# A change to a kernel

A Trainium2 kernel in raw Bass. Each change is traced through the code before it is run; then its result is given, and at the end why.

## The inputs

From the reference program:

~~~python
D_MODEL = 1024
BATCH = 1
SEQ = 512
DEPTH = 2
HEAD_DIM = 64
FOX_HEADS = 8
NSA_HEADS = 8
NSA_KV_HEADS = 2
NSA_GROUP = NSA_HEADS // NSA_KV_HEADS
CMP_BLOCK = 32
CMP_STRIDE = 16
CMP_HIDDEN = 4 * HEAD_DIM
SEL_BLOCK = 64
SEL_TOPK = 16
WINDOW = 512
Q_BLOCK = 128
ROPE_THETA = 500000.0
ROPE_DIM = HEAD_DIM // 4
D_FF = 4 * D_MODEL
RMS_EPS = 1e-6
FORGET_BIAS_INIT = 3.0
FORCE_SCORE = 1e6
NEG_BIG = -1e30
FOX_W = FOX_HEADS * HEAD_DIM
NSA_W = NSA_HEADS * HEAD_DIM
KV_W = NSA_KV_HEADS * HEAD_DIM
SPLITS = (FOX_W, FOX_W, FOX_W, FOX_HEADS, NSA_W, 6 * KV_W, 3 * NSA_HEADS, D_MODEL, D_MODEL)
D_IN = sum(SPLITS)
GRID_W = 64
ROPE_THETA_2 = 10000.0
EPS = 1e-6
PLE_DIM = 256
MLA_HEADS = 8
MLA_Q_LORA = 256
MLA_KV_LORA = 128
MLA_NOPE = 64
MLA_ROPE = 32
MLA_V = 64
GLA_HEADS = 4
GLA_DK = 64
GLA_DV = 128
GLA_GATE_RANK = 16
GLA_GATE_NORM = 16.0
GLA_CHUNK = 64
GQA_HEADS = 16
GQA_KV_HEADS = 4
GQA_HEAD_DIM = 64
N_EXPERTS = 16
EC_CAPACITY_FACTOR = 2
EXPERT_FF = 1024
def setup_inputs(seed=0):
    out = dict(first_inputs(seed))
    for name, value in second_inputs(seed + 1).items():
        if name != "x":
            out[name + "_2"] = value
    return out
def setup_inputs(seed=0):
    import zlib
    import numpy as np
    out = dict(_drawn_inputs(seed))
    spreads = {}
    factors = {'norm_mix': 5.205,
     'b_forget': 3.276,
     'cmp_pos': 8.0,
     'cmp_b1': 8.0,
     'cmp_b2': 6.051,
     'norm_mlp': 3.282,
     'mla_q_norm_2': 8.0,
     'mla_kv_norm_2': 8.0,
     'gla_gate_b_fwd_2': 8.0,
     'gla_gate_w_bwd_2': 3.178,
     'gla_gate_b_bwd_2': 8.0,
     'gla_norm_2': 8.0,
     'gqa_q_norm_2': 8.0,
     'gqa_k_norm_2': 8.0,
     'ple_gate_b_2': 8.0}
    for name, (base, spread) in spreads.items():
        noise = np.random.default_rng([zlib.crc32(name.encode()), seed]).standard_normal(out[name].shape)
        drawn = base * np.exp(spread * noise) if base else spread * noise
        out[name] = __import__('jax').numpy.asarray(drawn.astype(out[name].dtype))
    for name, factor in factors.items():
        out[name] = (out[name] * factor).astype(out[name].dtype)
    return out
~~~

## The kernel

This version passes the check below. Parts that the changes do not touch are left out, as marked.

~~~python
from contextlib import ExitStack, contextmanager
import numpy as np
import concourse.bass as bass
from concourse import mybir
F32 = mybir.dt.float32
F32R = mybir.dt.float32r
U32 = mybir.dt.uint32
ALU = mybir.AluOpType
ACT = mybir.ActivationFunctionType
AX = mybir.AxisListType
P = 128
T = 512
TT = T // P
D = 1024
DC = D // P
BANK = 512
NB = 8
RING = 4
SLOT = 2048
SPLITS = 2
EPS = 1e-6
NEG = -1e30
HD = 64
# ... lines 24 to 34 left out
NE = 16
CAP = 2 * T // NE
# ... lines 37 to 43 left out
    def __init__(self, eng, sem, base=0):
        self.eng, self.sem, self.n = eng, sem, base
# ... lines 46 to 65 left out
        self.hi, self.lo = hi, lo
    def __getitem__(self, key):
        return Pair(self.hi[key], self.lo[key])
def pair(nc, ctx, name, shape):
    return Pair(*(ctx.enter_context(nc.sbuf_tensor(f"{name}_{part}", shape, F32R)) for part in ("hi", "lo")))
def products(stationary, moving):
    return [(stationary.hi, moving.hi), (stationary.hi, moving.lo), (stationary.lo, moving.hi)]
class Ring:
    def __init__(self, nc, ctx):
        self.slots = ctx.enter_context(nc.sbuf_tensor("w_ring", [P, RING, SLOT], F32))
        self.sets = [[ctx.enter_context(nc.semaphore(f"w_ready{a}{s}")) for s in range(RING)] for a in range(2)]
        self.now = 0
    def slot(self, t, kc, n=None):
        return self.slots[:, t % RING, 0:kc * n if n else SLOT].rearrange("p (k n) -> p k n", k=kc)
    def prefetch(self, eng, tiles, n=RING):
# ... lines 81 to 83 left out
def W(dram, kc, c0, n, row0=0):
    return dram[row0:row0 + kc * P, c0:c0 + n].rearrange("(k p) n -> p k n", p=P)
def out(rows, cols, mm, a=None, v=None, behind=0):
    return Names(rows=rows, cols=cols, mm=mm, a=a, v=v, behind=behind)
def tile(kc, n, load, outs, fence=False, raw=False):
    return Names(kc=kc, n=n, load=load, outs=outs, fence=fence, raw=raw)
def flips(C, src, dst, n=DC, loads=()):
    return Names(C=C, src=src, dst=dst, n=n, loads=list(loads), rms=None)
def rms_flips(C, x, gain_dram, h, ring, tables):
    gain, st = tables[:, 0:DC], tables[:, DC:DC + 3 * TT].rearrange("p (a t) -> p a t", a=3)
    tm_rows = ring.slots[:, 2:4, :].rearrange("p a (b n) -> p (a b) n", n=D)
    return Names(C=C, src=lambda i, j: tm_rows[:, i, j * P:(j + 1) * P], dst=h, n=DC,
                 loads=[(gain, gain_dram.rearrange("(j p) -> p j", p=P))], rms=Names(x=x, gain=gain, st=st, rows=tm_rows))
def beside(names, sp, pe, act, dve, pool, sp_after=()):
    return Names(names=names, sp=sp, pe=pe, act=act, dve=dve, pool=pool, sp_after=dict(sp_after))
def gemm(nc, label, ps, ring, tiles, pre=0, nxt=(), lead=None, also=(), side=None, banks=NB):
# ... lines 100 to 116 left out
        done_a = [sum(o.a is not None for o in outs[:k + 1]) for k in range(len(outs))]
        done_v = [sum(o.v is not None for o in outs[:k + 1]) for k in range(len(outs))]
# ... lines 119 to 268 left out
def fm(w, acts, c0, rows, ks, **evac):
    return out(rows, T, [m for j, k in enumerate(ks) for m in products(w[:, j, c0:c0 + rows], acts[:, k, :])], **evac)
def tm(w, acts, i, c0, cols, ks, **evac):
    return out(P, cols, [m for j, k in enumerate(ks) for m in products(acts[:, k, i * P:(i + 1) * P], w[:, j, c0:c0 + cols])], **evac)
def to(dst, eng, scale=1.0, func=ACT.Copy):
    if eng == "A":
        return dict(a=lambda e, p, st: e.activation(dst, p, func, scale=scale))
    return dict(v=lambda e, p, st: e.tensor_scalar(dst, p, scale, None, ALU.mult))
# ... lines 277 to 313 left out
def norm_rows(nc, label, C, x, gain_dram, bias_dram, store=None):
    with ExitStack() as ctx:
        rows = ctx.enter_context(nc.sbuf_tensor(f"{label}_rows", [P, 2, D], F32))
        y = ctx.enter_context(nc.sbuf_tensor(f"{label}_y", [P, TT, D], F32))
        st = ctx.enter_context(nc.sbuf_tensor(f"{label}_st", [P, 5, TT], F32))
# ... lines 319 to 321 left out
        with stage(nc, label, "rows_in summed mean squares std rstd centred done stored") as (block, s):
# ... lines 323 to 335 left out
            def _(act):
                def total(i):
# ... lines 338 to 351 left out
            def _(dve):
# ... lines 353 to 357 left out
                for i in range(TT):
# ... lines 359 to 367 left out
                    else:
                        dve.scalar_tensor_tensor(y[:, i, :], x[:, i, :], col(LESS_MEAN, i), rows[:, 0, :], ALU.add, ALU.mult).then_inc(s.centred, 1)
                        dve.wait_ge(s.centred, i + 1)
                        dve.scalar_tensor_tensor(x[:, i, :], y[:, i, :], col(RSTD, i), rows[:, 1, :], ALU.mult, ALU.add).then_inc(s.done, 1)
S_BANK, T_BANK, O_BANK = 0, 4, 6
LAG = 3
def attention(nc, label, ps, C, groups, kind, oT, ring, nxt, cmp=None, scratch=None):
    units = [(g, i) for g in range(len(groups)) for i in range(TT)]
    nu = len(units)
    def keys(i):
        return {"causal": (i + 1) * P, "full": T}[kind]
# ... lines 379 to 388 left out
    pieces = [1 if c and (g == 0 or closes(g - 1)) else 0 for g, c in enumerate(gr.cmp for gr in groups)]
    mixed_by = [sum(TT + p for p in pieces[:g + 1]) for g in range(len(groups))]
    with ExitStack() as ctx:
        def sb(name, shape):
            return ctx.enter_context(nc.sbuf_tensor(f"{label}_{name}", shape, F32))
        sets = 1 if kind == "causal" else 2
        if cmp:
            probs = ring.slots[:, 2:4, :].rearrange("p a (b c n) -> p (a b) c n", b=2, c=2)
        else:
            probs = sb("probs", [P, LAG + 1, 2, T])
        probsT = sb("probsT", [P, sets, 2, TT, T])
# ... lines 400 to 406 stand in the diff
            def landing(g, i):
                n = keys(i)
                src = ps[:, T_BANK:T_BANK + 2, :].rearrange("p b n -> p (b n)")[:, 0:2 * n]
                return probsT[:, g % sets, :, 0:n // P, i * P:(i + 1) * P], src.rearrange("p (a k q) -> p a k q", a=2, q=P)
            def landed(eng, u):
                if on_act(u):
                    eng.wait_ge(s.copied_a, on_act(u))
                if on_dve(u):
                    eng.wait_ge(s.copied_v, on_dve(u))
# ... lines 416 to 419 left out
            def _(pe):
                def scores(u):
                    g, i = units[u]
                    n = keys(i)
                    if u >= 2:
                        pe.wait_ge(s.exped, 2 * (u - 1))
                    banks = [ps[:, S_BANK + 2 * (u % 2) + a, :] for a in range(2)]
# ... lines 427 to 498 left out
            @block.scalar
            def _(act):
                def exponentials(u):
                    g, i = units[u]
                    n = keys(i)
                    act.wait_ge(s.maxed, u + 1)
                    if u > LAG:
                        act.wait_ge(s.flipped, u - LAG)
                    if u >= 8:
# ... lines 508 to 514 stand in the diff
                        return
                    act.wait_ge(s.flipped, u + 1)
                    if g >= sets:
                        act.wait_ge(s.mixed, mixed_by[g - 1] - (TT - 1 - i) if kind == "causal" else mixed_by[g - 2])
                    act.activation(*landing(g, i), ACT.Copy).then_inc(s.copied_a, 1)
                def keep(g):
                    if closes(g):
                        act.wait_ge(s.mixed, mixed_by[g])
                        act.activation(oT.hi[:, groups[g].chunk, :], ps[:, O_BANK, :], ACT.Copy).then_inc(s.o_hi, 1)
                for step in range(nu + LAG + 2 + TT):
                    if cmp and step == 0:
# ... lines 526 to 532 left out
                    if cmp and step == LAG - 1:
                        act.wait_ge(s.c_flipped, 1)
                        act.activation(pcT[:, 0, :], ps[:, T_BANK, :], ACT.Copy).then_inc(s.c_copied, 1)
# ... lines 536 to 538 left out
            def _(pool):
                if cmp:
                    pool.wait_ge(s.c_inverse, 1)
                    shape = [P, 32, 32]
                    v = pc[:, :, :, :, :].rearrange("p a i r n -> p (a i r) n")
                    pool.tensor_tensor(v, v, c_small[:, 1, :].unsqueeze(2).broadcast_to(shape), ALU.mult).then_inc(s.c_normed, 1)
                for u in range(nu):
                    g, i = units[u]
                    n = keys(i)
                    pool.wait_ge(s.inverse, u + 1)
                    for a in range(2):
                        p = probs[:, u % (LAG + 1), a, 0:n]
                        if groups[g].gate:
                            ins = pool.tensor_scalar(p, p, inv[:, u % 8, a:a + 1], groups[g].gate(a, i), ALU.mult, ALU.mult)
                        else:
                            ins = pool.tensor_scalar(p, p, inv[:, u % 8, a:a + 1], None, ALU.mult)
                    ins.then_inc(s.normed, 1)
            @block.vector
            def _(dve):
                def peaks(u):
# ... lines 559 to 565 stand in the diff
                    if u >= 8:
                        dve.wait_ge(s.normed, u - 7)
                    dve.reciprocal(inv[:, u % 8, :], total[:, u % 8, :]).then_inc(s.inverse, 1)
                def take(u):
                    g, i = units[u]
                    if by_act[u]:
                        return
                    dve.wait_ge(s.flipped, u + 1)
                    if g >= sets:
                        dve.wait_ge(s.mixed, mixed_by[g - 1] - (TT - 1 - i) if kind == "causal" else mixed_by[g - 2])
                    dve.tensor_copy(*landing(g, i)).then_inc(s.copied_v, 1)
                def keep(g):
                    if closes(g):
                        c = groups[g].chunk
                        dve.wait_ge(s.o_hi, chunks_done[g])
                        dve.tensor_tensor(oT.lo[:, c, :], ps[:, O_BANK, :], oT.hi[:, c, :].bitcast(F32), ALU.subtract).then_inc(s.o_done, 1)
                v = pc[:, :, :, :, :].rearrange("p a i r n -> p (a i r) n") if cmp else None
                for step in range(nu + LAG + 2 + TT):
                    if cmp and step == 0:
                        dve.tensor_tensor(cmp.sel[:, :, :], C.ident[:, 0:H1].unsqueeze(2).broadcast_to([P, H1, P]),
                                          C.ident[:, LO:LO + H1].unsqueeze(2).broadcast_to([P, H1, P]), ALU.add).then_inc(s.sel_made, 1)
                        dve.wait_ge(s.c_scored, 1)
                        c_ps = ps[:, 6:8, :].rearrange("p a (j n) -> p (a j) n", n=32)
                        dve.tensor_reduce(c_small[:, 0, :], c_ps, AX.X, ALU.max).then_inc(s.c_max, 1)
                        dve.wait_ge(s.c_max, 1)
                        dve.tensor_tensor(v, c_ps, c_small[:, 0, :].unsqueeze(2).broadcast_to([P, 32, 32]), ALU.subtract).then_inc(s.c_less, 1)
# ... lines 592 to 613 left out
def rope(nc, label, ps, chunks, perm):
    with ExitStack() as ctx:
        tmp = ctx.enter_context(nc.sbuf_tensor(f"{label}_tmp", [P, 4, T], F32))
        with stage(nc, label, "swapped sined cosined added") as (block, s):
# ... lines 618 to 631 left out
            def _(dve):
                for n in range(len(chunks) + 1):
                    if n < len(chunks):
                        x, _, sin = chunks[n]
# ... lines 636 to 648 left out
    act_chain.link(act.activation(t, t, ACT.Exp, scale=-1.0))
    act.activation(t, t, ACT.Ln, bias=1.0).then_inc(dve_ready, 1)
# ... lines 651 to 658 left out
def block1_layer(nc, ps, ring, C, x, I, l):
    with ExitStack() as ctx:
        def sb(name, shape, c=ctx):
            return c.enter_context(nc.sbuf_tensor(name, shape, F32))
        w_in = I["w_in"][l]
# ... lines 664 to 666 left out
        with ExitStack() as c2:
            kvc, qa = sb("kvc", [P, 4, T], c2), sb("qa", [P, 4, T], c2)
            kc2, vc2 = kvc[:, 0:2, :], kvc[:, 2:4, :]
            negc = c2.enter_context(nc.sbuf_tensor("negc", [P, T], F32R))
# ... lines 671 to 684 left out
            def both(dst, ahead):
                def part(e, copy, p):
                    n = 0 if e == "A" else 1
                    copy(dst[0:64, n, :], p[64 * n:64 * n + 64])
                    return copy(dst[64:128, n, 0:T - ahead], p[64 * n:64 * n + 64, ahead:T])
                return dict(a=lambda e, p, st: part("A", lambda o, i: e.activation(o, i, ACT.Copy), p),
                            v=lambda e, p, st: part("V", lambda o, i: e.tensor_copy(o, i), p))
# ... lines 692 to 698 left out
            side = prepare_beside(ps, C, I, fg, g, kvc, negc, (qb, ksd, kwd), sga, sgb, tail, small, small_loads)
# ... lines 700 to 707 left out
            tiles += [gates(dst, COL_GA + 1024 * m + 256 * n, 2 * n) for m, dst in enumerate((sga, sgb)) for n in range(4)]
            kcmp, vcmp = side.kcmp, side.vcmp
            with ExitStack() as c3:
                lead = rms_flips(C, x, I["norm_mix"][l], h, ring, tail)
                with nc.allow_non_contiguous_dma("narrow columns"):
                    gemm(nc, "in", ps, ring, tiles, lead=lead, side=side, banks=PREP_BANKS)
            with ExitStack() as c3:
                sel = c3.enter_context(nc.sbuf_tensor("sel", [P, H1, P], F32R))
                def rows(a):
                    return slice(64 * a, 64 * a + 64)
                groups = []
# ... lines 719 to 731 stand in the diff
        with ExitStack() as c2:
            mixed = pair(nc, c2, "mixed", [P, DC, T])
            mixed_of.append(mixed)
            oT_of.append(h)
            w_out = residual_tiles(I["w_out"][l], mixed, x, 1.0)
            w_out[0].fence = True
            gemm(nc, "wy", ps, ring, y_tiles + w_out, 2)
    with ExitStack() as ctx:
        half = D_FF // 2
        yT = ctx.enter_context(nc.sbuf_tensor("yT", [P, DC, T], F32))
        h, u = pair(nc, ctx, "h2", [P, DC, T]), pair(nc, ctx, "u", [P, half // P, T])
        tmp = ctx.enter_context(nc.sbuf_tensor("relu", [P, 4, T], F32))
        def relu2(j):
            def a(e, p, st):
                if st.k >= 4:
                    e.wait_ge(st.s.evac_v, st.done_v[st.k - 4])
                st.chain.link(e.activation(tmp[:, st.k % 4, :], p, ACT.Relu))
                return e.activation(u.hi[:, j, :], tmp[:, st.k % 4, :], ACT.Square)
            def v(e, p, st):
                t = tmp[:, st.k % 4, :]
                st.chain.link(e.tensor_tensor(t, t, t, ALU.mult))
                return e.tensor_tensor(u.lo[:, j, :], t, u.hi[:, j, :].bitcast(F32), ALU.subtract)
# ... lines 754 to 764 left out
        tiles = up_tiles[0] + down_tiles[0] + up_tiles[1] + down_tiles[1]
        gemm(nc, "mlp", ps, ring, tiles, lead=rms_flips(C, x, I["norm_mlp"][l], h, ring, ctx.enter_context(nc.sbuf_tensor("n2_tables", [P, BANK], F32))))
        unflip_add(nc, "da", ps, C, yT, x)
def mix_tiles(I, l, sga, sgb):
    mixed_of, oT_of = [], []
    def first(j):
        return dict(v=lambda e, p, st: e.tensor_tensor(sga[:, j, :], p, sga[:, j, :], ALU.mult))
    def second(j):
        def v(e, p, st):
            mixed = mixed_of[0]
            st.chain.link(e.tensor_tensor(sgb[:, j, :], p, sgb[:, j, :], ALU.mult))
            e.wait_ge(st.s.evac_v, st.done_v[st.k - 4])
            st.chain.link(e.tensor_tensor(sga[:, j, :], sga[:, j, :], sgb[:, j, :], ALU.add))
            st.chain.link(e.tensor_copy(mixed.hi[:, j, :], sga[:, j, :]))
            return e.tensor_tensor(mixed.lo[:, j, :], sga[:, j, :], mixed.hi[:, j, :].bitcast(F32), ALU.subtract)
        return dict(v=v)
    tiles = [tile(4, 512, lambda slot, name=name, c=c: [(slot, W(I[name][l], 4, 512 * c, 512))],
                  lambda w, m=m, c=c, evac=evac: [out(P, T, [q for k in range(4) for q in products(w[:, k, j * P:(j + 1) * P], oT_of[0][:, 4 * m + k, :])],
                                                      **evac(4 * c + j)) for j in range(4)])
             for c in range(2) for m, (name, evac) in enumerate((("w_o_fox", first), ("w_o_nsa", second)))]
# ... lines 785 to 799 left out
def residual_tiles(w, actT, x, alpha):
    def add(i, n):
        d = x[:, i, 256 * n:256 * n + 256]
        return dict(v=lambda e, p, st: e.scalar_tensor_tensor(d, d, alpha, p, ALU.mult, ALU.add))
    return [tile(DC, 256, lambda slot, n=n: [(slot, W(w, DC, 256 * n, 256))],
                 lambda w, n=n: [tm(w, actT, i, 0, 256, range(DC), **add(i, n)) for i in range(TT)]) for n in range(4)]
def compress_tables(nc, ctx, I, l):
    def sb(name, shape):
        return ctx.enter_context(nc.sbuf_tensor(name, shape, F32))
# ... lines 809 to 821 left out
OUT_NARROW, OUT_BLOCKS, OUT_CMP, OUT_GA, OUT_GB = 6, 8, 29, 33, 41
# ... lines 823 to 827 left out
def prepare_beside(ps, C, I, fg, g, kvc, negc, rotated, sga, sgb, tail, small, small_loads):
    qb, ksd, kwd = rotated
    chunks = [(qb[:, j, :], j) for j in range(4)] + [(d[:, n, :], 4 + m) for m, d in enumerate((ksd, kwd)) for n in range(2)]
    pairs = len(chunks) // 2
    tmp, cos, sin, perm = sga[:, 0:4, :], sga[:, 4, :], sga[:, 5, :], sga[:, 7, 0:P]
    blk = sgb[:, 0:4, :].rearrange("p a n -> p (a n)")[:, 0:64 * N_CMP].rearrange("p (a j n) -> p a j n", a=2, j=16)
    fz, ft, ones = sgb[0:H1, 4, :], sgb[0:H1, 5:7, :], sgb[0:H1, 7, :]
# ... lines 835 to 839 left out
    FLIP_BANK, V_BANK, K_BANK, SWAP_BANK = 7, 7, 6, 6
    shape = [P, 2, 32]
    def sp(sp, s):
        for dst, src in ((cos, I["c_cos1"]), (sin, I["c_sin1"])):
            sp.dma_start(dst, src).then_inc(s.r_tables, 16)
    def load_small(sp, s):
        for dst, src in loads:
            sp.dma_start(dst, src).then_inc(s.small_in, 16)
    def swap_pair(p):
        def go(sp, s):
            for c in (2 * p, 2 * p + 1):
                k = chunks[c][1]
                sp.wait_ge(s.evac_a, s.done_a[k])
                if s.done_v[k]:
                    sp.wait_ge(s.evac_v, s.done_v[k])
            sp.wait_ge(s.r_zeroed, 1)
            if p >= 2:
                sp.wait_ge(s.r_added, 2 * (p - 1))
            for c in (2 * p, 2 * p + 1):
                x = chunks[c][0]
                for r in (0, 64):
                    sp.dma_start(tmp[r:r + 8, c % 4, :], x[r + 8:r + 16]).then_inc(s[f"r_swap{p}"], 16)
                    sp.dma_start(tmp[r + 8:r + 16, c % 4, :], x[r:r + 8]).then_inc(s[f"r_swap{p}"], 16)
        return go
    def rotate(p):
        def go(dve, s):
            dve.wait_ge(s[f"r_swap{p}"], 16 * 8)
            dve.wait_ge(s.r_tables, 32)
            for c in (2 * p, 2 * p + 1):
                dve.tensor_tensor(tmp[:, c % 4, :], tmp[:, c % 4, :], sin, ALU.mult).then_inc(s.r_sined, 1)
            for c in (2 * p, 2 * p + 1):
                x = chunks[c][0]
                dve.wait_ge(s.r_cosined, c + 1)
                dve.wait_ge(s.r_sined, c + 1)
                dve.tensor_tensor(x, x, tmp[:, c % 4, :], ALU.add).then_inc(s.r_added, 1)
        return go
    def pool(pool, s):
        pool.memset(tmp, 0.0).then_inc(s.r_zeroed, 1)
        pool.memset(ones, 1.0).then_inc(s.zeroed, 1)
        pool.memset(negc[:, :].bitcast(F32), 0.0).then_inc(s.zeroed, 1)
        pool.memset(kcmp, 0.0).then_inc(s.zeroed, 1)
        pool.memset(vcmp, 0.0).then_inc(s.zeroed, 1)
        pool.wait_ge(s.r_tables, 32)
        for p in range(pairs):
            pool.wait_ge(s[f"r_swap{p}"], 16 * 8)
            for c in (2 * p, 2 * p + 1):
                x = chunks[c][0]
                pool.tensor_tensor(x, x, cos, ALU.mult).then_inc(s.r_cosined, 1)
# ... lines 888 to 940 left out
        first = g[:, 0, 0:24].rearrange("p (h b) -> p h b", b=3)[:, :, 0]
# ... lines 942 to 962 left out
    side = beside(names, sp, {8: flip_gates, OUT_CMP: blocks_ready, OUT_GA + 1: second_layer, OUT_GA + 4: swap_compressed},
                  {11: forget, 13: open_gates, OUT_GA: rotations_done, OUT_GA + 2: keep_keys, OUT_GB + 4: forget_done},
                  {6: rotate(0), 7: rotate(1), 9: make_blocks, 11: rotate(2), 13: rotate(3), 15: sum_logs, OUT_GA + 3: keep_values, OUT_GA + 7: rotate_keys},
                  pool, {3: load_small, 6: swap_pair(0), 7: swap_pair(1), 8: swap_pair(2), 9: swap_pair(3)})
    side.update(kcmp=kcmp, vcmp=vcmp, h1=h1, blk=blk, b1=b1)
    return side
def sums_norm(nc, label, ps, C, jobs, add, back, ring=None, nxt=()):
    n_jobs, m = len(jobs), back.shape[0]
    with ExitStack() as ctx:
        sq = ctx.enter_context(nc.sbuf_tensor(f"{label}_sq", [P, 4, T], F32))
        r = ctx.enter_context(nc.sbuf_tensor(f"{label}_r", [m, 2, T], F32))
        rs, back_r = pair(nc, ctx, f"{label}_rs", [m, T]), ctx.enter_context(nc.sbuf_tensor(f"{label}_back", [m, n_jobs, P], F32R))
# ... lines 975 to 1011 left out
def gates_and_sums(nc, ps, tables, lr, cum):
    (cum, tot) = cum
    with ExitStack() as ctx:
        def sb(name, shape):
            return ctx.enter_context(nc.sbuf_tensor(name, shape, F32))
# ... lines 1017 to 1050 left out
def gla(nc, ps, ring, C, I, q, k, v, lr, r, og, tables):
    nch = T // GC
    with ExitStack() as ctx:
        def sb(name, shape, dt=F32):
            return ctx.enter_context(nc.sbuf_tensor(name, shape, dt))
# ... lines 1056 to 1085 left out
        st = ring.slots[:, :, :].rearrange("p (a b) (n e) -> p a b n e", a=2, n=nch)
        att = sb("att", [P, 2, 2, 2 * P])
        mask = sb("gmask", [P, 2, 2, 2 * P])
        gn, sg, sm = sb("gnorm", [P, P]), sb("gsq", [P, TT, 512]), sb("gsm", [P, 3, TT, 4])
# ... lines 1090 to 1185 left out
def even_mixer(nc, ps, ring, C, I, x, mixT, og, nxt):
    w_in, w_uq, w_ukv = I["w_in_even_2"][0], I["w_uq_2"][0], I["w_ukv_2"][0]
    E = EVEN
    with ExitStack() as ctx:
        def sb(name, shape, c=ctx):
            return c.enter_context(nc.sbuf_tensor(name, shape, F32))
        gains, add, back = sb("mla_g", [P, 3]), sb("add2", [P, 3, 2]), sb("back2", [2, 3, P])
        perm, cos, sin = sb("perm2", [96, 96]), sb("cos2", [96, T]), sb("sin2", [96, T])
        tables = [(gains[:, 0:2], I["mla_q_norm_2"][0].rearrange("(j p) -> p j", p=P)),
# ... lines 1195 to 1224 left out
        qh, kh, vm = sb("qh", [96, 8, T]), sb("kh", [96, 8, T]), sb("vm", [P, TT, 512])
        with ExitStack() as c2:
# ... lines 1227 to 1235 left out
            sums_norm(nc, "mn", ps, C, [(cq[:, 0, :], gains[:, 0:1]), (cq[:, 1, :], gains[:, 1:2]), (ckv[:, 0, :], gains[:, 2:3])],
                      add, back[:, :, :], ring, tiles)
            split_into(nc, "cs", [(cq[:, j, :] if j < 2 else ckv[:, 0, :], cs[:, j, :], None) for j in range(3)])
            gemm(nc, "uq", ps, ring, tiles, RING)
            rope(nc, "re", ps, [(c, cos, sin) for c in [qh[:, j, :] for j in range(8)] + [kx[:, :]]], perm)
            with stage(nc, "kp", "copied") as (block, s):
                @block.vector
                def _(dve):
                    for j in range(0, 8, 2):
                        dve.tensor_copy(kh[64:96, j, :], kx[64:96, :])
                @block.scalar
                def _(act):
# ... lines 1248 to 1272 stand in the diff
                    return e.activation(dst[64:128, 0, :], p[0:64], ACT.Copy)
                def v(e, p, st):
# ... lines 1275 to 1295 stand in the diff
        return ctx.enter_context(nc.sbuf_tensor(f"{name}{i}", shape, F32))
    rw, lg, aff = sb("rw", [P, DC, NE]), sb("lg", [P, TT, NE]), sb("aff", [P, TT, NE])
    mx, work, top = sb("mx", [P, 3, TT]), sb("work", [NE, 2, T]), sb("top", [NE, 8, 8])
    affT, ones = (pt[0:NE, 2 * m:2 * m + 2, :].rearrange("p t n -> p (t n)") for m in range(2))
    rws = pair(nc, ctx, f"rws{i}", [P, DC, NE])
    tri = [P, TT, NE]
    def sp(sp, s):
        with nc.allow_non_contiguous_dma("16 columns"):
            sp.dma_start(rw[:, :, :], I["router_w_2"][i].rearrange("(k p) n -> p k n", p=P)).then_inc(s.rw_in, 16)
        sp.dma_start(iota[:, :], I["c_iota"]).then_inc(s.iota_in, 16)
        sp.dma_start(pb[:, :], I["ple_gate_b_2"][i].rearrange("(a n) -> a n", a=4)).then_inc(s.pb_in, 16)
        for m in range(AHEAD):
            dst = E.front[:, m, :].rearrange("p (k n) -> p k n", k=2)
            sp.dma_start(dst, expert_rows(E.w1, RING + m)).then_inc(E.ready[m], 16)
        sp.wait_ge(s.placed, 1)
        sp.dma_start(pt[:, :, :], I["p_2"][i, 0].rearrange("(t p) n -> p t n", p=P)).then_inc(s.pt_in, 16)
    def pool(pool, s):
        pool.memset(ones[:, :], 1.0).then_inc(s.ones, 1)
        for t in range(TT):
            pool.wait_ge(s.x_hi, t + 1)
            pool.tensor_tensor(xs.lo[:, t, :], x[:, t, :], xs.hi[:, t, :].bitcast(F32), ALU.subtract).then_inc(s.x_lo, 1)
        pool.wait_ge(s.pos_done, 1)
        pool.tensor_copy(E.pos_now[:, :, :], pos[:, :, 0:2]).then_inc(s.staged, 1)
        pool.tensor_copy(E.aff_now.hi[:, :, :], aff_s.hi[:, :, 0:2]).then_inc(s.staged, 1)
        pool.tensor_copy(E.aff_now.lo[:, :, :], aff_s.lo[:, :, 0:2]).then_inc(s.staged, 1)
# ... lines 1321 to 1353 left out
    def gather_half(b):
        def go(pe, s):
            if b == 0:
                pe.wait_ge(s.selected, 1)
                pe.wait_ge(s.x_lo, TT)
            for j in range(4 * b, 4 * b + 4):
                mm = gather(pe, ps, ROUTE_A, xs, E, j)
            mm.then_inc(s.gathered, 1)
        return go
    def take_half(b):
        def go(act, s):
            act.wait_ge(s.gathered, b + 1)
            take_rows(act, ps, ROUTE_A, E, b).then_inc(s.xe_done, 1)
# ... lines 1367 to 1402 left out
        def go(dve, s):
            c = Chain(dve, s.top, 0 if lo == 0 else 1 + 2 * lo)
            if lo == 0:
                dve.wait_ge(s.aff_flipped, 1)
                c.link(dve.tensor_copy(affT[:, :], ps[0:NE, ROUTE_A, :]))
            for n in range(lo, hi):
                src = work[:, (n - 1) % 2, :] if n else affT[:, :]
                c.link(dve.max(top[:, n, :], src))
                c.link(dve.match_replace(work[:, n % 2, :], top[:, n, :], src, -1.0))
# ... lines 1412 to 1433 left out
AHEAD = 2
# ... lines 1435 to 1439 left out
    shape = [P, TT, 2, CAP]
# ... lines 1441 to 1451 left out
def experts(nc, ps, ring, C, w1, w3, w2, x, xs, iota, pos, aff_s, E, i):
# ... lines 1453 to 1458 left out
    with ExitStack() as ctx:
        def sb(name, shape, dt=F32):
            return ctx.enter_context(nc.sbuf_tensor(f"{name}{i}", shape, dt))
        back = sb("ex_back", [P, RING - AHEAD, SLOT])
        gate, hid, hidT = sb("gate", [P, 2, 512]), sb("hid", [P, 2, 512]), sb("hidT", [P, DC, P])
# ... lines 1464 to 1478 left out
        def first(it):
            return isinstance(it, int) and it == 0
# ... lines 1481 to 1654 left out
        def v(e, p, st):
            g = pg[0][:, t, cols]
            e.wait_ge(st.s.evac_a, st.done_a[4 * TT - 1])
            st.chain.link(e.tensor_tensor(g, p, g, ALU.mult))
            return e.scalar_tensor_tensor(x[:, t, cols], x[:, t, cols], ALPHA, g, ALU.mult, ALU.add)
        return out(P, 512, [m for k in range(2) for m in products(pT[0][:, k, t * P:(t + 1) * P], w[:, k, cols])], v=v)
# ... lines 1661 to 1664 left out
def block2_layer(nc, ps, ring, C, x, I, i):
    late = {n: [] for n in ("xT", "pT", "pb", "pg")}
    ple = ple_tiles(I, i, late["xT"], late["pT"], late["pb"], C, x, late["pg"])
    with ExitStack() as ctx:
# ... lines 1669 to 1673 left out
        else:
            og = ctx.enter_context(nc.sbuf_tensor("og", [P, TT, 512], F32))
            even_mixer(nc, ps, ring, C, I, x, mixT, og, w_o)
            lead = flips(C, lambda i, j: og[:, i, j * P:(j + 1) * P], mixT[:, 4:8, :], 4)
        gemm(nc, f"w_o{i}", ps, ring, w_o, RING, ple, lead)
    norm_rows(nc, f"ln1{i}", C, x, I["ln1_g_2"][i], I["ln1_b_2"][i])
    with ExitStack() as ctx:
        def sb(name, shape, c=ctx):
            return c.enter_context(nc.sbuf_tensor(f"{name}{i}", shape, F32))
# ... lines 1683 to 1687 left out
        E = Names(front=front, xe=xe, sel_now=sel_now, pos_now=pos_now, aff_now=aff_now,
                  ready=[ctx.enter_context(nc.semaphore(f"ex{i}_ready{n}")) for n in range(RING)], w1=I["w1_2"][i])
        with ExitStack() as c2:
# ... lines 1691 to 1694 left out
            side = route_beside(nc, c2, ps, C, x, xT, pt, pT, pb, I, iota, pos, aff_s, xs, E, i)
# ... lines 1696 to 1698 left out
def build(nc, I, result, sizes=None):
    with ExitStack() as ctx:
        def sb(name, shape):
            return ctx.enter_context(nc.sbuf_tensor(name, shape, F32))
        ps = ctx.enter_context(nc.psum_tensor("ps", [P, NB, BANK], F32))
        ring = Ring(nc, ctx)
        x = sb("x", [P, TT, D])
        columns = sb("columns", [P, 32])
        C = Names(ident=sb("ident", [P, P]), ones=sb("ones", [P, P]), cmp_row=columns[:, 0:1], eps=columns[:, 1:2],
                  **{n: ctx.enter_context(nc.sbuf_tensor(n, shape, F32R)) for n, shape in
                     (("ident_r", [P, P]), ("tri_neg", [P, P]), ("cmp_neg", [P, TT, 32]))})
        tri, cmp = ring.slots[:, 0, 0:P], ring.slots[:, 1, 0:P].rearrange("p (t n) -> p t n", t=TT)
# ... lines 1711 to 1736 left out
def constants():
# ... lines 1738 to 1746 left out
    c["c_cos1"], c["c_sin1"] = rope_tables(np.arange(T), inv, head * 2)
    c["c_cosc"], c["c_sinc"] = rope_tables(end, inv, head * 2)
    c["c_perm1"] = swap(P, (0, 64), 8)
    c["c_sin1"] = np.where((q % 64 < 8)[:, None], -c["c_sin1"], c["c_sin1"])
    for n, rot, rows, starts, size in ((2, 32, [16] * 64 + list(range(16)) * 2, (64,), 96), (3, 64, list(range(32)) * 4, (0, 64), P)):
        ax = rot // 2
        base = np.float32(10000.0) ** (-np.arange(0, ax, 2, dtype=np.float32) / np.float32(ax))
        row, col = np.arange(T) // 64, np.arange(T) % 64
        cr, sr = rope_tables(row, base, list(range(len(base))) + [len(base)])
# ... lines 1756 to 1769 stand in the diff
    c["c_gmask"] = np.stack([low.T, low])
    c["c_iota"] = np.tile(np.arange(CAP, dtype=np.float32), (P, 1))
    return {n: np.ascontiguousarray(a, dtype=np.float32) for n, a in c.items()}
def kernel(**inputs):
    import concourse.bacc as bacc
    from concourse.bass_utils import run_bass_kernel_spmd
    nc = bacc.Bacc("TRN2", target_bir_lowering=False, num_devices=1)
    arrays = {n: np.ascontiguousarray(a) for n, a in inputs.items()}
    arrays.update(constants())
    aps = {n: nc.dram_tensor(f"in_{n}", a.shape, mybir.dt.from_np(a.dtype), kind="ExternalInput").ap() for n, a in arrays.items()}
# ... lines 1780 to 1783 left out
~~~

## The check

Each version is built for the chip and then run in the instruction-level simulator with its race detector on. The run must end, and the outputs must be finite and agree with the reference within bounds. A version can fail by a data race, a semaphore race, a deadlock, NaN or inf, wrong values, a read of memory that it has not written, or a refusal by the build. The simulator fills memory that was never written with NaN and refuses most reads of bytes that still belong to an earlier tile.

## Change 1, to the kernel above

~~~diff
--- before.py
+++ after.py
@@ -400,7 +400,7 @@
         top, total, inv = (sb(n, [P, 8, 2]) for n in ("top", "total", "inv"))
         if cmp:
             pc, pcT, c_small = scratch[:, 0:2, :].rearrange("p a (i r n) -> p a i r n", i=TT, r=4), scratch[:, 2:4, :], sb("csmall", [P, 2, 32])
-        names = "scored maxed exped inverse normed flipped copied_a copied_v mixed o_hi o_done"
+        names = "scored peaked maxed exped inverse normed flipped copied_a copied_v mixed o_hi o_done"
         if cmp:
             names += " sel_made c_scored c_max c_less c_exped c_sum c_inverse c_normed c_flipped c_copied"
         with stage(nc, label, names) as (block, s):
@@ -508,7 +508,8 @@
                         act.wait_ge(s.inverse, u - 7)
                     for a in range(2):
                         act.activation(probs[:, u % (LAG + 1), a, 0:n], ps[:, S_BANK + 2 * (u % 2) + a, 0:n], ACT.Exp,
-                                       bias=top[:, u % 8, a:a + 1], accum_out=total[:, u % 8, a:a + 1]).then_inc(s.exped, 1)
+                                       bias=top[:, u % 8, a:a + 1], accum_out=total[:, u % 8, a:a + 1],
+                                       scale=groups[g].sharp(i)[:, a:a + 1] if groups[g].sharp else 1.0).then_inc(s.exped, 1)
                 def take(u):
                     g, i = units[u]
                     if not by_act[u]:
@@ -559,7 +560,12 @@
                     g, i = units[u]
                     dve.wait_ge(s.scored, u + 1)
                     b = S_BANK + 2 * (u % 2)
-                    dve.tensor_reduce(top[:, u % 8, :], ps[:, b:b + 2, 0:keys(i)], AX.X, ALU.max, negate=True).then_inc(s.maxed, 1)
+                    peak = dve.tensor_reduce(top[:, u % 8, :], ps[:, b:b + 2, 0:keys(i)], AX.X, ALU.max, negate=True)
+                    if groups[g].sharp:
+                        peak.then_inc(s.peaked, 1)
+                        dve.wait_ge(s.peaked, u + 1)
+                        peak = dve.tensor_tensor(top[:, u % 8, :], top[:, u % 8, :], groups[g].sharp(i), ALU.mult)
+                    peak.then_inc(s.maxed, 1)
                 def inverses(u):
                     g, i = units[u]
                     dve.wait_ge(s.exped, 2 * (u + 1))
@@ -719,13 +725,13 @@
                 for c in range(4):
                     groups.append(Names(chunk=c, qk=lambda a, c=c: (qa[rows(a), c, :], ka[rows(a), c, :]),
                                         v=lambda a, kb, c=c: va[:, kb, 128 * c + 64 * a:128 * c + 64 * a + 64],
-                                        bias=lambda a, n, c=c: (sel[:, 2 * c + a, :], negc[:, 0:n]), gate=None, cmp=None))
+                                        bias=lambda a, n, c=c: (sel[:, 2 * c + a, :], negc[:, 0:n]), gate=None, cmp=None, sharp=None))
                 for c in range(4):
                     for b, kk in ((1, ksd), (2, kwd)):
                         groups.append(Names(chunk=4 + c, qk=lambda a, c=c, kk=kk: (qb[rows(a), c, :], kk[rows(a), c // 2, :]),
                                             v=lambda a, kb, c=c, b=b: vsw[:, kb, (b - 1) * 128 + c // 2 * 64:(b - 1) * 128 + c // 2 * 64 + 64],
                                             bias=None, gate=lambda a, i, c=c, b=b: g[:, i, 6 * c + 3 * a + b:6 * c + 3 * a + b + 1],
-                                            cmp=slice(32 * c, 32 * c + 32) if b == 1 else None))
+                                            cmp=slice(32 * c, 32 * c + 32) if b == 1 else None, sharp=None))
                 cmp = Names(sel=sel, qk=lambda c, a: (qb[rows(a), c, :], kcmp[rows(a), c // 2, :]), v=vcmp,
                             gate=g[:, :, 0:24:3].rearrange("q i (r a) -> q a i r", a=2))
                 attention(nc, "at", ps, C, groups, "causal", h, ring, y_tiles, cmp, kvc)
@@ -1248,25 +1254,17 @@
                     for j in range(1, 8, 2):
                         act.activation(kh[64:96, j, :], kx[64:96, :], ACT.Copy)
         groups = [Names(chunk=c, qk=lambda a, c=c: (qh[:, 2 * c + a, :], kh[:, 2 * c + a, :]),
-                        v=lambda a, kb, c=c: vm[:, kb, HD * (2 * c + a):HD * (2 * c + a) + HD], bias=None, gate=None, cmp=None) for c in range(4)]
+                        v=lambda a, kb, c=c: vm[:, kb, HD * (2 * c + a):HD * (2 * c + a) + HD], bias=None, gate=None, cmp=None, sharp=None) for c in range(4)]
         attention(nc, "mla", ps, C, groups, "full", mixT, ring, nxt)
 def odd_mixer(nc, ps, ring, C, I, x, mixT, nxt):
     w_in = I["w_in_odd_2"][0]
     with ExitStack() as ctx:
         def sb(name, shape, c=ctx):
             return c.enter_context(nc.sbuf_tensor(name, shape, F32))
-        gains, add, back = sb("gqa_g", [P, 2]), sb("add3", [P, 12, 24]), sb("back3", [24, 12, P])
-        perm, cos, sin = sb("perm3", [P, P]), sb("cos3", [P, T]), sb("sin3", [P, T])
-        gn = [I[n][0].rearrange("(d a) -> d a", a=1) for n in ("gqa_q_norm_2", "gqa_k_norm_2")]
-        tables = ([(gains[64 * m:64 * m + 64, n:n + 1], gn[n]) for m in range(2) for n in range(2)]
-                  + [(add[:, :, :], I["c_add3"]), (back[:, :, :], I["c_back3"]), (perm[:, :], I["c_perm3"]), (cos[:, :], I["c_cos3"]),
-                     (sin[:, :], I["c_sin3"])])
-        q, k, v = sb("oq", [P, 8, T]), sb("ok", [P, 4, T]), sb("ov", [P, TT, 256])
+        q, k, v, rq = sb("oq", [P, 8, T]), sb("ok", [P, 4, T]), sb("ov", [P, TT, 256]), sb("orq", [P, TT, 16])
         with ExitStack() as c2:
             h = pair(nc, c2, "xT_o", [P, DC, T])
-            tiles = [tile(DC, 256, lambda slot, n=n: [(slot, W(w_in, DC, 256 * n, 256))],
-                          lambda w, n=n: [fm(w, h, 128 * j, P, range(DC), **to(q[:, 2 * n + j, :], "AV"[j])) for j in range(2)])
-                     for n in range(4)]
+            side = heads_beside(nc, c2, ps, C, I, q, k, rq)
             def both(dst):
                 def a(e, p, st):
                     e.activation(dst[0:64, 0, :], p[0:64], ACT.Copy)
@@ -1275,21 +1273,163 @@
                     e.tensor_copy(dst[0:64, 1, :], p[64:128])
                     return e.tensor_copy(dst[64:128, 1, :], p[64:128])
                 return dict(a=a, v=v)
-            tiles.append(tile(DC, 256, lambda slot: [(slot, W(w_in, DC, 1024, 256))],
-                              lambda w: [fm(w, h, 128 * j, P, range(DC), **both(k[:, 2 * j:2 * j + 2, :])) for j in range(2)]))
+            tiles = [tile(DC, 256, lambda slot: [(slot, W(w_in, DC, 1024, 256))],
+                          lambda w: [fm(w, h, 128 * j, P, range(DC), **both(k[:, 2 * j:2 * j + 2, :])) for j in range(2)])]
+            tiles += [tile(DC, 256, lambda slot, n=n: [(slot, W(w_in, DC, 256 * n, 256))],
+                           lambda w, n=n: [fm(w, h, 128 * j, P, range(DC), **side.query(2 * n + j)) for j in range(2)])
+                      for n in range(4)]
             tiles.append(tile(DC, 256, lambda slot: [(slot, W(w_in, DC, 1280, 256))],
                               lambda w: [tm(w, h, i, 0, 256, range(DC), **to(v[:, i, :], "AV"[i % 2])) for i in range(TT)]))
             with nc.allow_non_contiguous_dma("narrow columns"):
-                gemm(nc, "oi", ps, ring, tiles, lead=flips(C, lambda i, j: x[:, i, j * P:(j + 1) * P], h), also=tables)
-        with ExitStack() as c2:
-            chunks = [q[:, j, :] for j in range(8)] + [k[:, j, :] for j in range(4)]
-            sums_norm(nc, "on", ps, C, [(c, gains[:, (n >= 8):(n >= 8) + 1]) for n, c in enumerate(chunks)], add, back[:, :, :])
-            rope(nc, "ro", ps, [(c, cos, sin) for c in chunks], perm)
+                gemm(nc, "oi", ps, ring, tiles, lead=flips(C, lambda i, j: x[:, i, j * P:(j + 1) * P], h), side=side, banks=HEAD_BANKS)
         def rows(a):
             return slice(64 * a, 64 * a + 64)
         groups = [Names(chunk=c, qk=lambda a, c=c: (q[rows(a), c, :], k[rows(a), c // 2, :]),
-                        v=lambda a, kb, c=c: v[:, kb, HD * (c // 2):HD * (c // 2) + HD], bias=None, gate=None, cmp=None) for c in range(8)]
+                        v=lambda a, kb, c=c: v[:, kb, HD * (c // 2):HD * (c // 2) + HD], bias=None, gate=None, cmp=None,
+                        sharp=lambda i, c=c: rq[:, i, 2 * c:2 * c + 2]) for c in range(8)]
         attention(nc, "gqa", ps, C, groups, "full", mixT, ring, nxt)
+HEAD_BANKS = 4
+def heads_beside(nc, ctx, ps, C, I, q, k, rq):
+    def sb(name, shape, dt=F32):
+        return ctx.enter_context(nc.sbuf_tensor(name, shape, dt))
+    Q_OUT, V_OUT = 2, 10
+    turning = [(q[:, 0:2, :], 0), (q[:, 2:4, :], 1), (k[:, :, :], None), (q[:, 4:6, :], 2), (q[:, 6:8, :], 3)]
+    before = [sum(x.shape[1] for x, _ in turning[:n]) for n in range(len(turning) + 1)]
+    gains, ones, back = sb("gqa_g", [P, 2]), sb("add3", [P, 4]), sb("back3", [8, 4, P])
+    back_r = sb("back3_r", [8, 4, P], F32R)
+    cos, sin = sb("cos3", [P, T]), sb("sin3", [P, T])
+    sq, tmp = sb("on_sq", [P, 4, T]), sb("on_tmp", [P, 4, T])
+    rk, rs = sb("on_rk", [P, TT, 8]), pair(nc, ctx, "on_rs", [8, T])
+    gn = [I[n][0].rearrange("(d a) -> d a", a=1) for n in ("gqa_q_norm_2", "gqa_k_norm_2")]
+    tables = ([(gains[64 * m:64 * m + 64, n:n + 1], gn[n]) for m in range(2) for n in range(2)]
+              + [(ones[:, :], I["c_add3"]), (back[:, :, :], I["c_back3"]), (cos[:, :], I["c_cos3"]), (sin[:, :], I["c_sin3"])])
+    SUM_BANK, FLIP_BANK, SPREAD_BANK = 4, 5, 6
+    k_sums = ps[:, SUM_BANK, 0:32].rearrange("p (i h) -> p i h", i=TT)
+    q_sums = ps[:, SUM_BANK, 64:128].rearrange("p (i h) -> p i h", i=TT)
+    def query(c):
+        def a(e, p, st):
+            if c >= 4:
+                e.wait_ge(st.s.n_summed, 1 + (c - 4) // 2 + 1)
+            elif c == 0:
+                e.wait_ge(st.s.n_summed, 1)
+            return e.activation(sq[:, c % 4, :], p, ACT.Square)
+        def v(e, p, st):
+            return e.tensor_scalar(q[:, c, :], p, gains[:, 0:1], None, ALU.mult)
+        return dict(a=a, v=v)
+    def sp(sp, s):
+        pass
+    def load_tables(sp, s):
+        for dst, src in tables:
+            sp.dma_start(dst, src).then_inc(s.n_tables, 16)
+    def swaps(sp, s):
+        for n, (x, g) in enumerate(turning):
+            if g is not None:
+                sp.wait_ge(s.evac_v, s.done_v[Q_OUT + 2 * g + 1])
+            for m in range(x.shape[1]):
+                c = before[n] + m
+                if g is None:
+                    sp.wait_ge(s.n_scaled, m + 1)
+                if c >= 4:
+                    sp.wait_ge(s.n_added, c - 3)
+                for b in (0, 64):
+                    sp.dma_start(tmp[b:b + 32, c % 4, :], x[b + 32:b + 64, m, :]).then_inc(s[f"n_swap{n}"], 16)
+                    sp.dma_start(tmp[b + 32:b + 64, c % 4, :], x[b:b + 32, m, :]).then_inc(s[f"n_swap{n}"], 16)
+    def square_keys(act, s):
+        act.wait_ge(s.n_tables, 16 * len(tables))
+        act.activation(back_r[:, :, :], back[:, :, :], ACT.Copy).then_inc(s.n_ones, 1)
+        act.wait_ge(s.evac_a, s.done_a[1])
+        act.wait_ge(s.evac_v, s.done_v[1])
+        for m in range(4):
+            act.activation(sq[:, m, :], k[:, m, :], ACT.Square).then_inc(s.n_squared, 1)
+    def tables_in(dve, s):
+        dve.wait_ge(s.n_tables, 16 * len(tables))
+    def sum_keys(pe, s):
+        pe.wait_ge(s.n_tables, 16 * len(tables))
+        pe.wait_ge(s.n_squared, 4)
+        for m in range(4):
+            for i in range(TT):
+                mm = pe.matmul(k_sums[:, i, 2 * m:2 * m + 2], sq[:, m, i * P:(i + 1) * P], ones[:, 0:2], start=True, stop=True)
+        mm.then_inc(s.n_summed, 1)
+    def sum_queries(g):
+        def go(pe, s):
+            pe.wait_ge(s.evac_a, s.done_a[Q_OUT + 2 * g + 1])
+            for m in (2 * g, 2 * g + 1):
+                for i in range(TT):
+                    mm = pe.matmul(q_sums[:, i, 2 * m:2 * m + 2], sq[:, m % 4, i * P:(i + 1) * P], ones[:, 0:2], start=True, stop=True)
+            mm.then_inc(s.n_summed, 1)
+        return go
+    def root_keys(act, s):
+        act.wait_ge(s.n_summed, 1)
+        act.activation(rk[:, :, :], k_sums, ACT.Sqrt, scale=1.0 / HD, bias=C.eps[:, :]).then_inc(s.n_std, 1)
+    def root_queries(g):
+        def go(act, s):
+            act.wait_ge(s.n_summed, g + 2)
+            act.activation(rq[:, :, 4 * g:4 * g + 4], q_sums[:, :, 4 * g:4 * g + 4], ACT.Sqrt, bias=ones[:, 2:3]).then_inc(s.n_std, 1)
+        return go
+    def invert_keys(dve, s):
+        dve.wait_ge(s.n_std, 1)
+        dve.reciprocal(rk[:, :, :], rk[:, :, :]).then_inc(s.n_inverse, 1)
+    def invert_queries(g):
+        def go(dve, s):
+            dve.wait_ge(s.n_std, g + 2)
+            dve.reciprocal(rq[:, :, 4 * g:4 * g + 4], rq[:, :, 4 * g:4 * g + 4]).then_inc(s.n_inverse, 1)
+        return go
+    def flip_keys(pe, s):
+        pe.wait_ge(s.n_inverse, 1)
+        for i in range(TT):
+            mm = pe.transpose(ps[0:8, FLIP_BANK, i * P:(i + 1) * P], rk[:, i, :], C.ident[:, :])
+        mm.then_inc(s.n_flipped, 1)
+    def split_hi(act, s):
+        act.wait_ge(s.n_flipped, 1)
+        act.activation(rs.hi[:, :], ps[0:8, FLIP_BANK, :], ACT.Copy).then_inc(s.n_hi, 1)
+    def split_lo(dve, s):
+        dve.wait_ge(s.n_hi, 1)
+        dve.tensor_tensor(rs.lo[:, :], ps[0:8, FLIP_BANK, :], rs.hi[:, :].bitcast(F32), ALU.subtract).then_inc(s.n_lo, 1)
+    def spread_keys(pe, s):
+        pe.wait_ge(s.n_lo, 1)
+        pe.wait_ge(s.n_ones, 1)
+        for m in range(4):
+            if m >= 2:
+                pe.wait_ge(s.n_scaled, m - 1)
+            pe.matmul(ps[:, SPREAD_BANK + m % 2, :], back_r[:, m, :], rs.hi[:, :], start=True, stop=False)
+            pe.matmul(ps[:, SPREAD_BANK + m % 2, :], back_r[:, m, :], rs.lo[:, :], start=False, stop=True).then_inc(s.n_spread, 1)
+    def scale_keys(dve, s):
+        for m in range(4):
+            dve.wait_ge(s.n_spread, m + 1)
+            dve.scalar_tensor_tensor(k[:, m, :], k[:, m, :], gains[:, 1:2], ps[:, SPREAD_BANK + m % 2, :], ALU.mult, ALU.mult).then_inc(s.n_scaled, 1)
+    def rotate(n):
+        x = turning[n][0]
+        chunks = range(before[n], before[n + 1])
+        def go(dve, s):
+            dve.wait_ge(s[f"n_swap{n}"], 64 * len(chunks))
+            for c in chunks:
+                dve.tensor_tensor(tmp[:, c % 4, :], tmp[:, c % 4, :], sin[:, :], ALU.mult).then_inc(s.n_sined, 1)
+            for m, c in enumerate(chunks):
+                dve.wait_ge(s.n_cosined, c + 1)
+                dve.wait_ge(s.n_sined, c + 1)
+                dve.tensor_tensor(x[:, m, :], x[:, m, :], tmp[:, c % 4, :], ALU.add).then_inc(s.n_added, 1)
+        return go
+    def then(first, second):
+        def go(eng, s):
+            first(eng, s)
+            second(eng, s)
+        return go
+    def pool(pool, s):
+        pool.wait_ge(s.n_tables, 16 * len(tables))
+        for n, (x, _) in enumerate(turning):
+            pool.wait_ge(s[f"n_swap{n}"], 64 * x.shape[1])
+            for m in range(x.shape[1]):
+                pool.tensor_tensor(x[:, m, :], x[:, m, :], cos[:, :], ALU.mult).then_inc(s.n_cosined, 1)
+    names = ("n_tables n_ones n_squared n_summed n_std n_inverse n_flipped n_hi n_lo n_spread n_scaled n_swap0 n_swap1 n_swap2 n_swap3 n_swap4 "
+             "n_cosined n_sined n_added")
+    side = beside(names, sp,
+                  {3: sum_keys, 5: then(flip_keys, sum_queries(0)), 6: spread_keys, 7: sum_queries(1), 9: sum_queries(2), V_OUT + 1: sum_queries(3)},
+                  {2: square_keys, 4: root_keys, 5: split_hi, 7: root_queries(0), 9: root_queries(1), V_OUT: root_queries(2), V_OUT + 2: root_queries(3)},
+                  {2: tables_in, 4: invert_keys, 5: then(split_lo, rotate(0)), 6: scale_keys, 7: then(invert_queries(0), rotate(1)), 8: rotate(2),
+                   9: then(invert_queries(1), rotate(3)), V_OUT: invert_queries(2), V_OUT + 2: rotate(4), V_OUT + 3: invert_queries(3)},
+                  pool, {1: load_tables, 5: swaps})
+    side.update(query=query)
+    return side
 ROUTE_A, ROUTE_B = 6, 7
 def route_beside(nc, ctx, ps, C, x, xT, pt, pT, pb, I, iota, pos, aff_s, xs, E, i):
     def sb(name, shape):
@@ -1756,14 +1896,16 @@
         cc, sc = rope_tables(col, base, list(range(len(base))))
         cos, sin = (np.concatenate([a[:-1], b, a[-1:]]) for a, b in ((cr, cc), (sr, sc)))
         c[f"c_cos{n}"], c[f"c_sin{n}"], c[f"c_perm{n}"] = cos[rows], sin[rows], swap(size, starts, rot // 2)
-    for n, row_of in ((2, [(0, 0, 256), (0, 0, 256), (1, 1, 128)]), (3, [(2 * j, 2 * j + 1, HD) for j in range(12)])):
+    c["c_sin3"] = np.where((q % 64 < 32)[:, None], -c["c_sin3"], c["c_sin3"])
+    c["c_add3"] = np.stack([q < HD, q >= HD, np.full(P, HD * EPS), 0 * q], 1)
+    c["c_back3"] = np.stack([np.stack([(q // HD == r % 2) & (m == r // 2) for m in range(4)]) for r in range(8)])
+    for n, row_of in ((2, [(0, 0, 256), (0, 0, 256), (1, 1, 128)]),):
         m = max(b for _, b, _ in row_of) + 1
         add = np.zeros((P, len(row_of), m), np.float32)
         for j, (a, b, width) in enumerate(row_of):
             add[0:HD, j, a] = 1.0 / width
             add[HD:P, j, b] = 1.0 / width
-        scale = np.array([HD ** -0.5 if n == 3 and j < 8 else 1.0 for j in range(len(row_of))])
-        c[f"c_add{n}"], c[f"c_back{n}"] = add, (add > 0).transpose(2, 1, 0) * scale[None, :, None]
+        c[f"c_add{n}"], c[f"c_back{n}"] = add, (add > 0).transpose(2, 1, 0)
     c["c_zero"] = np.zeros((GRANK, 256))
     c["c_reset"] = np.tile((np.arange(T) % GC != 0).astype(np.float32), (P, 1))
     low = np.kron(np.eye(2), np.tril(np.ones((GC, GC))))
~~~

### Trace

1. The diff, hunk by hunk.
   - `attention`: adds semaphore `peaked`.
   - Exponentials: `scale` is `sharp(i)[:, a:a+1]` or 1.0.
   - Peaks: an extra DVE multiply on `top[:, u % 8, :]`.
   - Block 1 and `mla` groups: gain `sharp=None`.
   - `odd_mixer`: `sums_norm` and `rope` go; keys become outs 0-1, queries outs 2-9, values outs 10-13; `rq` [128,4,16] is new; `gemm` runs with `banks=4`.
   - `heads_beside`: new buffers `sq`, `tmp`, `rk`, `rs`, `back_r`; PSUM bank 4 (sums), 5 (flip), 6-7 (spread).
   - Constants: signed `c_sin3`, `c_add3` [128,4], `c_back3` [8,4,128].

2. Is the softmax still the same function? Queries are scaled by the gain only, and `rq` is the reciprocal of sqrt(sum + 64·EPS), since `c_add3` column 2 holds `HD * EPS`. That equals rstd/8. Scores times `rq`, with bias −max·`rq`, give the old exponent because `rq` is positive. Head `2c + a` reads column `2c + a`. The values agree.

3. Is the in-place multiply on `top` safe? The reduce increments `peaked`, DVE waits for `u + 1`, and only the multiply increments `maxed`. The Trainium skill's VectorE page says a same-engine read-after-write needs such a wait, and it is present. With `sharp=None`, `peaked` is never waited on, and `maxed` comes from the reduce as before.

4. Do the constants fit? `c_back3` stacks 8 values of r over 4 values of m: [8,4,128], one where q//64 = r%2 and m = r//2. Matmul m with K=8 therefore spreads rows 2m and 2m+1 onto the two halves. `k_sums` has 4·8 = 32 columns and `q_sums` has 4·16 = 64. The swap exchanges 32-row halves and `c_sin3` is negative where q%64 < 32, which matches the removed permutation.

5. Table reads: `load_tables` makes 8 DMAs, and every waiter waits for 128. `tables_in` at DVE hook 2 precedes the gain use at out 2 if hooks run before their out. The hook placement inside `gemm` is left out; the numbering (keys 0-1 finished, hook 2) fits the "before" reading.

6. The `sq` ring. `square_keys` fills slots 0-3; `query(0)` waits for `n_summed` 1 before overwriting slot 0, and queries 1-3 follow it on ACT. Query 4 (slot 0) waits for 2, after `sum_queries(0)` read slots 0-1; query 6 waits for 3. The last, query 7, also reuses its slot after `sum_queries(1)`. This closes.

7. Key chain, run by hand. PE hook 3 sums after `n_squared` 4. ACT hook 4 makes the root and DVE hook 4 inverts. PE hook 5 flips after `n_inverse` 1. ACT and DVE hook 5 split the result. PE hook 6 spreads after `n_lo`; for m=2 it waits for `n_scaled` 1 and for m=3 it waits for 2, so banks 6 and 7 are free. DVE's first read of its own `k` rows follows `n_spread`, whose chain includes `evac_v` of out 1. No cycle appears.

8. Swaps and rotation. Each chunk gives 4 DMAs, or 64. `rotate(0)` waits for 128, `rotate(2)` for 256. A chunk c ≥ 4 waits for `n_added` c−3 before reusing `tmp` slot c%4. For c=4 that is 1, from `rotate(0)`; for c=11 it is 8, from `rotate(2)`. Pool multiplies only after the swap DMA has landed. SP issues swaps at tile index 5, whose slot was tile 1's; tile 1 ends at out 3, so no cycle forms with DVE hook 5.

9. Query evacuation: ACT squares `p` and DVE scales the same `p`. Could both read one bank together? `relu2.v` reads what `relu2.a` wrote with no wait of its own, so `gemm` must order v behind a when both are present. The exact line is left out.

10. Now bank 4. In the hooks of `heads_beside`, PE writes it in `sum_keys` and four `sum_queries`; ACT reads it in `root_keys` and four `root_queries`. First trip: `sum_queries(0)` at PE hook 5 follows `flip_keys`, which waited for `n_inverse` 1, so `root_keys` has finished. That trip closes.

11. Second trip: `root_queries(0)` sits at ACT hook 7, waits for `n_summed` 2 and reads `q_sums[:, :, 0:4]`, bank 4. `sum_queries(1)` sits at PE hook 7 and waits only for `pe.wait_ge(s.evac_a, s.done_a[Q_OUT + 2 * g + 1])`, that is out 5. ACT evacuates out 5, then out 6, and only then reaches hook 7. So the PE wait is met before the root starts. Does another PE wait stand for the root? `spread_keys` waits for `n_lo`, `n_ones` and `n_scaled` 1-2, none of which follows `n_std` 2. For its PSUM bank, out 6 itself needs at most the evacuation of out 2. Nothing on PE waits for `n_std`.

12. Does time separate them? Once out 6 is complete, ACT squares 512 columns, about 600 ns, then reads bank 4. PE goes directly to eight fp32 matmuls into bank 4, each loading 128 stationary columns. The read can fall in the middle of those writes. The columns differ, 0-3 against 4-7 of each row, but all 128 partitions and the bank are shared.

13. The Trainium skill's PSUM page states that a TensorE write and a ScalarE read in one bank and quadrant collide at disjoint columns too, and that the reader mostly gets wrong data. The same shape repeats: `root_queries(1)` at ACT hook 9 against `sum_queries(2)` at PE hook 9 (waits for out 7), and `root_queries(2)` at hook 10 against `sum_queries(3)` at hook 11 (waits for out 9). In the last pair a value out lies between, but still no wait.

14. Remaining places: `rq` is written by ACT, inverted by DVE after `n_std`, and read in a later stage. `sq` and `tmp` are 8 KiB each, beside 32 KiB for `h`; the growth is modest. `back_r` is written before `n_ones`, which PE waits for.

15. Weighing: arithmetic, rings and hook order hold up. The standing fault is bank 4, where PE's next pair of sums is unordered with ACT's root of the previous pair. The doubt is whether the check treats disjoint columns in one bank as a conflict. The forecast is an unordered PE write and ACT read of one PSUM bank.

Verdict before the run: it fails with a data race (chance of passing: 37 in 100).

### Result

The version failed with a data race.

~~~text
PsumBankConflict: PSUM bank conflict (core 0): Activation READ(ps) and the earlier PE WRITE(ps) both use PSUM bank 4, partitions 0-31, and nothing orders them: the earlier instruction is PE instruction #11728 and engine Activation is only synchronized with PE instructions through #11720.
Prior Instruction I-12976 :  PE Matmult out=[dt.float32@ps_set+2166:[[4096, 128], [1, 2]]] in=[dt.float32@add3_set:[[4, 128], [1, 2]], dt.float32@on_sq_set+1920:[[2048, 128], [1, 128]]] start_tensor_calc=True stop_tensor_calc=True tile_size=(128, 128) tile_position=(0, 0)  update:S[oi_n_summed]++1
Current Instruction I-13234 : ACT Activation wait:S[oi_n_summed]>=2 out=[dt.float32@orq_set:[[64, 128], [16, 4], [1, 4]]] in=[dt.float32@ps_set+2112:[[4096, 128], [16, 4], [1, 4]], dt.float32@add3_set+2:[[4, 128], [1, 1]], 1, 0] func=ActivationFunctionType.Sqrt  update:S[oi_n_std]++1
~~~

## Trying a fix

Steps 11 to 13 found this fault. PE #11728, writing ps+2166, is the last matmul of `sum_queries(1)`; Activation, reading ps+2112 in `root_queries(0)`, is synchronized only through #11720. Each `sum_queries(g)` must wait for the preceding root's `n_std`, which is count g + 1.

~~~diff
--- before.py
+++ after.py
@@ -1354,4 +1354,5 @@
         def go(pe, s):
             pe.wait_ge(s.evac_a, s.done_a[Q_OUT + 2 * g + 1])
+            pe.wait_ge(s.n_std, g + 1)
             for m in (2 * g, 2 * g + 1):
                 for i in range(TT):
~~~

`root_keys` brings `n_std` to 1 and `root_queries(g)` to g + 2, so the wait for g + 1 covers every earlier bank 4 read. The new risk is a cycle: ACT hook 7 needs only `sum_queries(0)` and likely earlier outs, and hooks 9 and 10 likewise, so none should form. No space is added. A fault hidden behind the first one is the larger doubt. Chance of passing: 83 in 100.

The patched version passed the check.

The pass confirms that `n_std` g + 1 removes the reported conflict and closes no cycle; the patched version was not run on a chip. The patch cures the fault. At g = 0 the wait adds no order, since `flip_keys` already waited for `n_inverse`. Given up is any overlap of a later pair's sums with the root before it. That ACT's hooks need only earlier outs is a guess at left-out lines of `gemm`, marked "likely".

## Why change 1 failed

The Trainium skill's PSUM page gives the rule: a TensorE write and a ScalarE read in one bank and quadrant collide even at disjoint columns, and the reader mostly gets wrong data. A chip could therefore give wrong results too, if the two accesses overlap in time. Before the change, `sums_norm` made these sums in a call of its own after `gemm`; its body is left out.

The trace in hindsight. The forecast was right. Steps 10 to 13 decided it, and step 11 named the exact pair that the message prints. The result settles the doubt in step 15: the checker does count disjoint columns of one bank. The two later pairs of step 13 were not reported; the patched version orders them with `n_std` 3 and 4. Step 9 rested on left-out lines of `gemm` and an analogy with `relu2`. The hook placement in steps 5, 7, 8 and 11 was likewise inferred, and the overlap in step 12 was an estimate from it.

To carry over. When partial results of several rounds share one PSUM bank in the same 32-partition quadrants, check that each new round's TensorE writes are ordered after the ScalarE or VectorE read of the previous round, by a wait of their own or through a chain of waits such as `flip_keys` gives at g = 0. A wait for the new round's inputs alone does not give that order where, as here, those inputs are signalled before that read, and disjoint columns do not help.
